# A change to a kernel

A Trainium2 kernel in Tile. Each change is traced through the code before it is run; then its result is given, and at the end why.

## The inputs

From the reference program:

~~~python
D_MODEL = 1024
BATCH = 1
SEQ = 1024
DEPTH = 1
D_RNN = D_MODEL
RNN_HEADS = 8
RNN_BLOCK = D_RNN // RNN_HEADS
RNN_CONV = 4
RG_C = 8.0
ATT_HEADS = 8
HEAD_DIM = 128
ATT_WIDTH = ATT_HEADS * HEAD_DIM
Q_BLOCK = 128
D_FF = 3 * D_MODEL
FFN_CONV = 3
EPS = 1e-6
IN_SPLITS = (D_RNN, D_RNN, ATT_WIDTH, ATT_WIDTH, ATT_WIDTH, D_MODEL, D_MODEL)
D_IN = sum(IN_SPLITS)
kernel_name = "hybrid_rglru_stickbreak_adaln_convffn"
_drawn_inputs = setup_inputs
def setup_inputs(seed: int = 0) -> dict:
    key = jax.random.key(seed)
    ks = jax.random.split(key, 24)
    n = jax.random.normal
    L, D = DEPTH, D_MODEL
    u = jax.random.uniform(ks[10], (L, D_RNN), minval=0.9, maxval=0.999)
    a0 = u ** (1.0 / RG_C)
    lam = jnp.log(a0) - jnp.log1p(-a0)
    return {
        "x": n(ks[0], (BATCH, SEQ, D), jnp.float32),
        "c": n(ks[1], (BATCH, D), jnp.float32),
        "ada_w": n(ks[2], (L, D, 6 * D), jnp.float32) * (0.5 * D ** -0.5),
        "ada_b": n(ks[3], (L, 6 * D), jnp.float32) * 0.01,
        "norm1_g": 1.0 + 0.05 * n(ks[4], (L, D), jnp.float32),
        "w_in": n(ks[5], (L, D, D_IN), jnp.float32) * D ** -0.5,
        "conv_w": n(ks[6], (L, RNN_CONV, D_RNN), jnp.float32) * RNN_CONV ** -0.5,
        "conv_b": n(ks[7], (L, D_RNN), jnp.float32) * 0.01,
        "rg_wa": n(ks[8], (L, RNN_HEADS, RNN_BLOCK, RNN_BLOCK), jnp.float32) * RNN_BLOCK ** -0.5,
        "rg_ba": n(ks[9], (L, D_RNN), jnp.float32) * 0.01,
        "rg_wx": n(ks[11], (L, RNN_HEADS, RNN_BLOCK, RNN_BLOCK), jnp.float32) * RNN_BLOCK ** -0.5,
        "rg_bx": n(ks[12], (L, D_RNN), jnp.float32) * 0.01,
        "rg_lambda": lam.astype(jnp.float32),
        "q_norm_g": 1.0 + 0.05 * n(ks[13], (L, HEAD_DIM), jnp.float32),
        "k_norm_g": 1.0 + 0.05 * n(ks[14], (L, HEAD_DIM), jnp.float32),
        "w_out": n(ks[15], (L, D, D), jnp.float32) * D ** -0.5,
        "norm2_g": 1.0 + 0.05 * n(ks[16], (L, D), jnp.float32),
        "ffn_up": n(ks[17], (L, D, 2 * D_FF), jnp.float32) * D ** -0.5,
        "ffn_conv_w": n(ks[18], (L, FFN_CONV, 2 * D_FF), jnp.float32) * FFN_CONV ** -0.5,
        "ffn_conv_b": n(ks[19], (L, 2 * D_FF), jnp.float32) * 0.01,
        "ffn_down": n(ks[20], (L, D_FF, D), jnp.float32) * D_FF ** -0.5,
    }
def setup_inputs(seed=0):
    import zlib
    import numpy as np
    out = dict(_drawn_inputs(seed))
    spreads = {}
    factors = {'ada_b': 2.856,
     'conv_b': 5.451,
     'rg_ba': 64.0,
     'rg_bx': 25.317,
     'q_norm_g': 8.0,
     'k_norm_g': 8.0,
     'ffn_conv_b': 8.0}
    for name, (base, spread) in spreads.items():
        noise = np.random.default_rng([zlib.crc32(name.encode()), seed]).standard_normal(out[name].shape)
        drawn = base * np.exp(spread * noise) if base else spread * noise
        out[name] = __import__('jax').numpy.asarray(drawn.astype(out[name].dtype))
    for name, factor in factors.items():
        out[name] = (out[name] * factor).astype(out[name].dtype)
    return out
~~~

## The kernel

This version passes the check below. Parts that the changes do not touch are left out, as marked.

~~~python
import math
from contextlib import ExitStack
import concourse.bass as bass
import concourse.tile as tile
from concourse import mybir
from concourse._compat import with_exitstack
from concourse.masks import make_identity
F32 = mybir.dt.float32
F32R = mybir.dt.float32r
I32 = mybir.dt.int32
BF16 = mybir.dt.bfloat16
AF = mybir.ActivationFunctionType
ALU = mybir.AluOpType
P = 128
S = 1024
D = 1024
NB = D // P
H2 = 512
HEADS = 8
DFF = 3072
NF = DFF // P
GRP = 6
EPS = 1e-6
RG_C = 8.0
COLS = [("g1", 8), ("cb", 8), ("ba", 8), ("bx", 8), ("lam", 8), ("g2", 8), ("gq", 1), ("gk", 1), ("cw", 32),
        ("ab", 48), ("fb", 48), ("fw", 144)]
BUFS = {"raw": 2, "wh": 4, "wl": 4, "pre": 4, "beta": 3, "sg": 4}
WHOLE = (5, 7)
AHEAD = 2000
@with_exitstack
def trunk(ctx, tc, x, x_t, c, cols, ada_t, w_in, rg_w, w_out, ffn_up, ffn_down, out):
    nc = tc.nc
    out = out[0]
    mm = nc.tensor.matmul
    act = nc.scalar.activation
    tt = nc.vector.tensor_tensor
    stt = nc.vector.scalar_tensor_tensor
    tsc = nc.vector.tensor_scalar
    cst = ctx.enter_context(tc.tile_pool(name="cst", bufs=1))
    A = ctx.enter_context(tc.tile_pool(name="A", bufs=32))
    B = ctx.enter_context(tc.tile_pool(name="B", bufs=8))
    wstack = ExitStack()
    W = wstack.enter_context(tc.tile_pool(name="W", bufs=2))
    def atile(name):
        return A.tile([P, H2], F32R, tag="a", name=name)
    def btile(name):
        return B.tile([P, S], F32, tag="b", name=name)
    def lo_of(out_, full, hi_):
        return tt(out=out_, in0=full, in1=hi_.bitcast(F32), op=ALU.subtract)
    ident = cst.tile([P, P], F32, name="ident")
    make_identity(nc, ident)
    sel = W.tile([P, 4, P], F32, tag="raw", name="sel").rearrange("p k m -> p (k m)")[:, :256].rearrange("p (a b) -> p a b", a=16)
    nc.gpsimd.memset(sel, 0.0)
    nc.gpsimd.affine_select(out=sel, in_=sel, compare_op=ALU.not_equal, fill=1.0, base=0,
                            pattern=[[1, 16], [-1, 16]], channel_multiplier=0)
    selr = cst.tile([P, 16, 16], F32R, name="selr")
    nc.vector.tensor_copy(selr, sel)
    par = cst.tile([P, sum(k for _, k in COLS)], F32, name="par")
    nc.sync.dma_start(par, cols)
    mod = cst.tile([P, 48], F32, name="mod")
    first, n0 = {}, 0
    for name, k in COLS:
        first[name] = n0
        n0 += k
    def col(name, j=0, k=1):
        return par[:, first[name] + j:first[name] + j + k]
    one = ExitStack()
    pp = one.enter_context(tc.tile_pool(name="m1p", bufs=1, space=bass.MemoryType.PSUM))
    cb = one.enter_context(tc.tile_pool(name="cb", bufs=1)).tile([P, D], F32, name="cb")
    gqs = cst.tile([P, 1], F32, name="gqs")
    def rsqrt(pool, src, p, n, scale, name):
        m = pool.tile([P, n], F32, tag="rs_m", name=name + "m", bufs=1)[:p]
        y = pool.tile([P, n], I32, tag="rs_y", name=name + "y", bufs=1)[:p]
        r = pool.tile([P, n], F32, tag="rs_r", name=name + "r", bufs=1)[:p]
        t = pool.tile([P, n], F32, tag="rs_t", name=name + "t", bufs=1)[:p]
# ... lines 76 to 79 left out
        for _ in range(3):
# ... lines 81 to 87 left out
    s1 = cst.tile([P, NB], F32, name="s1")
    s2 = cst.tile([P, NB], F32, name="s2")
    sp8 = cst.tile([P, NB], F32, name="sp8")
    nsp8 = cst.tile([P, NB], F32, name="nsp8")
    m1 = one.enter_context(tc.tile_pool(name="m1", bufs=1))
    def wsplit(w, j, n, name, ahead=AHEAD, lo_eng=None):
        kk = 4 // n
        parts = []
        with tc.high_priority(offset=ahead):
            for i in range(NB // kk):
                raw = W.tile([P, kk, n * P], F32, tag="raw", name=f"{name}r{i}", bufs=2)
                for b in range(n):
                    nc.sync.dma_start(raw[:, :, b * P:(b + 1) * P], w[j + b, :, kk * i:kk * i + kk, :])
                wh = W.tile([P, kk, n * P], F32R, tag="wh", name=f"{name}h{i}", bufs=4)
                wl = W.tile([P, kk, n * P], F32R, tag="wl", name=f"{name}l{i}", bufs=4)
                nc.scalar.copy(wh, raw)
                (lo_eng or nc.vector).tensor_tensor(out=wl, in0=raw, in1=wh.bitcast(F32), op=ALU.subtract)
                parts.append((wh, wl))
        return parts
    def dot(t, n):
        stt(out=t, in0=t, scalar=1.0, in1=cb, op0=ALU.mult, op1=ALU.mult, accum_out=mod[:, n:n + 1])
    def modulate(t, n):
        dot(t, n)
        tt(out=mod[:, n:n + 1], in0=mod[:, n:n + 1], in1=col("ab", n), op=ALU.add)
    def halves(t, hf):
        return t[:, hf * H2:(hf + 1) * H2]
    def gemm(acc, parts, hi, lo, hfs, ks=range(NB)):
        for k in ks:
            wh, wl = parts[k // 4]
            for i, (w, r) in enumerate(((wh, hi), (wh, lo), (wl, hi))):
                for hf in hfs:
                    mm(acc[hf], w[:, k % 4], r[k][hf], start=(k == 0 and i == 0), stop=(k == NB - 1 and i == 2))
    ab1 = cst.tile([P, NB], F32, name="ab1")
    nc.vector.tensor_scalar_add(ab1, col("ab", 8, 8), 1.0)
    ada_rows = ada_t.rearrange("(n p) k -> n p k", p=P)
    def load_modulation(j):
        if j == 0:
            both = m1.tile([P, 2, D], F32, tag="vh", name="ada0")
            sh, sc = both[:, 0], both[:, 1]
            nc.sync.dma_start(sc, ada_rows[8])
            nc.sync.dma_start(sh, ada_rows[0])
        elif j % 3 < 2:
            both = m1.tile([P, 2, D], F32, tag=("vh", "vl")[j % 3], name=f"ada{j}")
            nc.sync.dma_start(both, ada_t.rearrange("(n p) k -> p n k", p=P)[:, j:j + 9:8, :])
            sh, sc = both[:, 0], both[:, 1]
        else:
            sh = m1.tile([P, D], F32, tag="ah", name=f"ada{j}", bufs=2)
            sc = m1.tile([P, D], F32, tag="al", name=f"ada{8 + j}", bufs=2)
            nc.sync.dma_start(sc, ada_rows[8 + j])
            nc.sync.dma_start(sh, ada_rows[j])
        return sc, sh
    def scale_shift(j, sc, sh):
        if j:
            dot(sc, 8 + j)
        dot(sh, j)
        stt(out=s1[:, j:j + 1], in0=mod[:, 8 + j:9 + j], scalar=ab1[:, j:j + 1], in1=col("g1", j),
            op0=ALU.add, op1=ALU.mult)
        return tt(out=mod[:, j:j + 1], in0=mod[:, j:j + 1], in1=col("ab", j), op=ALU.add)
    def first_split(comp, rtag, htag, ltag, eng):
        parts = []
        for i in range(2):
            raw = (W if rtag == "raw" else m1).tile([P, 4, P], F32, tag=rtag, name=f"w{comp}_0r{i}", bufs=BUFS[rtag])
            nc.sync.dma_start(raw, w_in[comp * NB, :, 4 * i:4 * i + 4, :])
            wh = (W if htag == "wh" else m1).tile([P, 4, P], F32R, tag=htag, name=f"w{comp}_0h{i}", bufs=BUFS[htag])
            wl = (W if ltag == "wl" else m1).tile([P, 4, P], F32R, tag=ltag, name=f"w{comp}_0l{i}", bufs=BUFS[ltag])
            nc.scalar.copy(wh, raw)
            eng.tensor_tensor(out=wl, in0=raw, in1=wh.bitcast(F32), op=ALU.subtract)
            parts.append((wh, wl))
        return parts
    R2 = 32 + NB
    tmp = m1.tile([P, H2], F32, tag="prr", name="sel2f", bufs=4)[:, :NB * R2].rearrange("p (a b) -> p a b", a=NB)
    nc.gpsimd.memset(tmp, 0.0)
    for d in (0, 32):
        nc.gpsimd.affine_select(out=tmp, in_=tmp, compare_op=ALU.not_equal, fill=1.0, base=d,
                                pattern=[[1, NB], [-1, R2]], channel_multiplier=0)
    sel2 = m1.tile([P, H2], F32R, tag="prr", name="sel2", bufs=4)[:, :NB * R2].rearrange("p (a b) -> p a b", a=NB)
    nc.vector.tensor_copy(sel2, tmp)
    er = m1.tile([P, NB, P], F32R, tag="ada", name="er")[:R2]
# ... lines 166 to 168 left out
    eps = cst.tile([P, 1], F32, name="eps")
    nc.gpsimd.memset(eps, EPS)
    xnT = [btile(f"xnT{j}") for j in range(NB)]
    for j in range(NB):
        nc.sync.dma_start(xnT[j], x_t[j * P:(j + 1) * P, :])
    nc.sync.dma_start(cb, c.broadcast_to((P, D)))
    ada0 = load_modulation(0)
    first_w = {3: first_split(3, "raw", "wh", "wl", nc.gpsimd)}
    first_w[2] = first_split(2, "pre", "wh", "wl", nc.gpsimd)
    ada1 = load_modulation(1)
    first_w[6] = first_split(6, "pre", "beta", "sg", nc.gpsimd)
    st = pp.tile([P, H2], F32, tag="st", name="stx")[:R2, :P]
    with tc.high_priority(offset=AHEAD):
        for j in range(NB):
            sq = m1.tile([P, S], F32, tag="y", name=f"sq{j}", bufs=2)
# ... lines 184 to 187 left out
            else:
                sh = m1.tile([P, S], F32R, tag="ah", name=f"sh{j}", bufs=2)
                sl_ = m1.tile([P, S], F32R, tag="al", name=f"sl{j}", bufs=2)
                act(sh, xnT[j], AF.Square)
                if j in (1, 3, 6):
                    act(sq, xnT[j], AF.Square)
                else:
                    eng = nc.gpsimd if j % 2 == 0 else nc.vector
                    eng.tensor_tensor(out=sq, in0=xnT[j], in1=xnT[j], op=ALU.mult)
                lo_of(sl_, sq, sh)
# ... lines 198 to 203 left out
        def small(tag, dt=F32):
            return m1.tile([P, P], dt, tag=tag, name=f"x{tag}")[:R2]
# ... lines 206 to 212 left out
        tt(out=t_, in0=t_, in1=m, op=ALU.mult)
# ... lines 214 to 216 left out
        rbs = m1.tile([P, S], F32, tag="y", name="rbs", bufs=2)
        rb = [pp.tile([P, H2], F32, tag=tag, name=f"rb{tag}") for tag in ("st", "py")]
# ... lines 219 to 224 left out
    first_acc = {comp: [pp.tile([P, H2], F32, tag=tag, name=f"acc{comp}_0_{hf}", bufs=2) for hf in range(2)]
                 for comp, tag in ((3, "acc"), (2, "z"), (6, "tp"))}
    for j in range(NB):
        loaded = ada0 if j == 0 else ada1 if j == 1 else load_modulation(j)
        with ExitStack() as queued:
            for ins in (split_done,) if j == 0 else (after, done) if j == 1 else (los[j - 2], done):
                queued.enter_context(tc.issue_after(ins.ins))
            done = scale_shift(j, *loaded)
        with tc.high_priority(offset=AHEAD):
            if j > 0:
                nc.gpsimd.tensor_tensor(out=xnT[j], in0=xnT[j], in1=rbs, op=ALU.mult)
            for hf in range(2):
                sl = halves(xnT[j], hf)
                hi[j][hf] = atile(f"hh{j}_{hf}")
                lo[j][hf] = atile(f"hl{j}_{hf}")
                for dst in (hi[j][hf], sl):
                    act(dst, sl, AF.Identity, bias=mod[:, j:j + 1], scale=s1[:, j:j + 1])
# ... lines 242 to 247 left out
    tu = cst.tile([P, NB], F32, name="tu")
    ts_ = cst.tile([P, NB], F32, name="ts_")
    tz = cst.tile([P, NB], F32, name="tz")
# ... lines 251 to 254 left out
    tt(out=ts_, in0=ts_, in1=tu, op=ALU.mult)
    tt(out=tz, in0=ts_, in1=ts_, op=ALU.mult)
    nc.vector.memset(tu, 1.0 / 17)
    for m in (15, 13, 11, 9, 7, 5, 3, 1):
        tt(out=tu, in0=tu, in1=tz, op=ALU.mult)
        nc.vector.tensor_scalar_add(tu, tu, 1.0 / m)
    tt(out=tu, in0=tu, in1=ts_, op=ALU.mult)
# ... lines 262 to 267 left out
    dram = ctx.enter_context(tc.tile_pool(name="dr", bufs=1, space=bass.MemoryType.DRAM))
    ybd = dram.tile([HEADS, P, S], F32, name="ybd")
    gts = dram.tile([2, D], F32, name="gts")
    rkd = dram.tile([HEADS, S], F32, name="rkd")
    x2d = dram.tile([NB, P, D], F32, name="x2d")
    h2d = dram.tile([NB, P, H2], F32, name="h2d")
    td = dram.tile([NF, P, S], F32, name="td")
    def proj(comp, h, evac):
        parts = wsplit(w_in, comp * NB + h, 1, f"w{comp}_{h}") if h or comp not in first_acc else None
        for hf in range(2):
            if parts:
                acc = pp.tile([P, H2], F32, tag="acc", name=f"acc{comp}_{h}_{hf}", bufs=2)
                gemm({hf: acc}, parts, hi, lo, (hf,))
            else:
                acc = first_acc[comp][hf]
            with tc.high_priority(offset=AHEAD):
                evac(hf, acc)
    def pre(name):
        return m1.tile([P, H2], F32, tag="pre", name=name, bufs=4)
    def prr(name):
        return m1.tile([P, H2], F32R, tag="prr", name=name, bufs=4)
    def squares(st, base, hf, acc, nm):
        sh, sq, sl_ = prr(f"sh{nm}"), pre(f"sq{nm}"), prr(f"sl{nm}")
        act(sh, acc, AF.Square)
        act(sq, acc, AF.Square)
        lo_of(sl_, sq, sh)
        for s_ in (sh, sl_):
            for t in range(4):
                row = base + 4 * hf + t
                mm(st, selr[:, row], s_[:, t * P:(t + 1) * P], start=(row == 0 and s_ is sh),
                   stop=(row == 15 and s_ is sl_))
    def qk(h):
        st = pp.tile([P, H2], F32, tag="st", name=f"st{h}", bufs=1)[:16, :P]
        kg = [None, None]
        def evac_k(hf, acc):
            kg[hf] = pre(f"kg{h}_{hf}")
            act(kg[hf], acc, AF.Identity, scale=col("gk"))
            squares(st, 0, hf, acc, f"k{h}_{hf}")
        qh = B.tile([P, S], F32R, tag="b", name=f"qh{h}")
        ql = B.tile([P, S], F32R, tag="b", name=f"ql{h}")
        def evac_q(hf, acc):
            act(halves(qh, hf), acc, AF.Identity, scale=gqs)
            stt(out=halves(ql, hf), in0=acc, scalar=gqs, in1=halves(qh, hf).bitcast(F32),
                op0=ALU.mult, op1=ALU.subtract)
            squares(st, 8, hf, acc, f"q{h}_{hf}")
        proj(3, h, evac_k)
        proj(2, h, evac_q)
        with tc.high_priority(offset=AHEAD):
            r16 = rsqrt(m1, st, 16, P, 1.0 / P, f"r{h}")
            ptr = pp.tile([P, H2], F32, tag="st", name=f"rt{h}", bufs=1)[:, :16]
            nc.tensor.transpose(ptr, r16, ident[:16, :16])
            rkq = m1.tile([P, 24], F32, tag="rkq", name=f"rkq{h}", bufs=2)
            nc.vector.tensor_copy(rkq[:, 0:16], ptr)
            nc.vector.tensor_scalar_mul(rkq[:, 16:24], ptr[:, 8:16], -1.0)
            nc.sync.dma_start(rkd[h].rearrange("(t p) -> t p", p=P), r16[:NB])
            kh = B.tile([P, S], F32R, tag="b", name=f"kh{h}")
            kl = B.tile([P, S], F32R, tag="b", name=f"kl{h}")
            for hf in range(2):
                rb = m1.tile([P, H2], F32, tag="prr", name=f"rb{h}_{hf}", bufs=4)
                nc.sync.dma_start(rb, halves(rkd[h:h + 1], hf).broadcast_to((P, H2)))
                tt(out=kg[hf], in0=rb, in1=kg[hf], op=ALU.mult)
                nc.scalar.copy(halves(kh, hf), kg[hf])
                lo_of(halves(kl, hf), kg[hf], halves(kh, hf))
        return qh, ql, kh, kl, rkq
    def values(h):
        parts = wsplit(w_in, 4 * NB + h, 2, f"wv{h}")
        vh = m1.tile([P, NB, 2 * P], F32R, tag="vh", name=f"vh{h}")
        vl = m1.tile([P, NB, 2 * P], F32R, tag="vl", name=f"vl{h}")
        for tq in range(4):
            hf = tq // 2
            acc = pp.tile([P, H2], F32, tag="acc", name=f"accv{h}_{tq}", bufs=2)
            for k in range(NB):
                wh, wl = parts[k // 2]
                for t in range(2):
                    ts_ = slice((tq % 2 * 2 + t) * P, (tq % 2 * 2 + t + 1) * P)
                    for i, (r, w) in enumerate(((hi, wh), (hi, wl), (lo, wh))):
                        mm(acc[:, t * 2 * P:(t + 1) * 2 * P], r[k][hf][:, ts_], w[:, k % 2],
                           start=(k == 0 and i == 0 and t == 0),
# ... lines 346 to 352 left out
    def attention(h, y, qh, ql, kh, kl, rkq, vt):
        vh, vl = vt
        d0 = (h % 2) * P
        for g in range(NB // 2):
            nslab = (2 * g + 5) // 4
            ah = [m1.tile([P, 4, 2, P], F32R, tag="ah", name=f"ah{h}_{g}_{i}", bufs=2) for i in range(nslab)]
            al = [m1.tile([P, 4, 2, P], F32R, tag="al", name=f"al{h}_{g}_{i}", bufs=2) for i in range(nslab)]
            for e in range(2):
# ... lines 361 to 364 left out
                for i in range((qb + 4) // 4 - 1, -1, -1):
# ... lines 366 to 368 left out
                    z = pp.tile([P, H2], F32, tag="z", name=f"z{h}_{qb}_{i}", bufs=2)
# ... lines 370 to 372 left out
                    beta = m1.tile([P, H2], F32, tag="beta", name=f"beta{h}_{qb}_{i}", bufs=3)
                    st = m1.tile([P, H2 + 1], F32, tag="st", name=f"stk{h}_{qb}_{i}", bufs=3)
                    act(st[:, :n], z[:, :n], AF.Sigmoid, scale=rkq[:, 16 + qb:17 + qb])
                    act(beta[:, :n], z[:, :n], AF.Sigmoid, scale=rkq[:, 8 + qb:9 + qb])
                    if last:
                        for part, fill in ((st[:, n - P:n], 1.0), (beta[:, n - P:n], 0.0)):
                            nc.gpsimd.affine_select(out=part, in_=part, compare_op=ALU.is_gt, fill=fill, base=0,
                                                    pattern=[[-1, P]], channel_multiplier=1)
                    if last:
                        nc.gpsimd.memset(st[:, n:n + 1], 1.0)
                    else:
                        nc.gpsimd.tensor_copy(st[:, n:n + 1], right)
                    rev = st[:, 0:n][:, ::-1]
                    nc.vector.tensor_tensor_scan(out=rev, data0=rev, data1=rev,
                                                 initial=1.0 if last else right,
                                                 op0=ALU.mult, op1=ALU.bypass)
                    right = st[:, 0:1]
                    last_tt = tt(out=beta[:, :n], in0=beta[:, :n], in1=st[:, 1:n + 1], op=ALU.mult)
                    nk = n // P
                    tp = pp.tile([P, H2], F32, tag="tp", name=f"tp{h}_{qb}_{i}", bufs=2)
# ... lines 393 to 397 left out
            ada = m1.tile([P, D], F32, tag="ada", name=f"ada{h}_{g}")
            nc.sync.dma_start(ada, ada_rows[16 + 4 * h + g])
            with tc.issue_after(last_tt.ins):
                modulate(ada, 16 + 4 * h + g)
            py = pp.tile([P, H2], F32, tag="py", name=f"py{h}_{g}", bufs=1)
            nkb = 2 * g + 2
            for kb in range(nkb):
                e0 = 1 if kb == 2 * g + 1 else 0
                for i, (vv, aa) in enumerate(((vh, ah), (vh, al), (vl, ah))):
                    mm(py[:, e0 * P:2 * P], vv[:, kb, d0:d0 + P], aa[kb // 4][:, kb % 4, e0:2],
                       start=(kb == 0 and i == 0), stop=(kb == nkb - 1 and i == 2))
            nc.scalar.copy(y[:, 2 * g * P:(2 * g + 2) * P], py[:, :2 * P])
    def gate_b(h):
        sg = []
        def evac_g(hf, acc):
            g = m1.tile([P, H2], F32, tag="sg", name=f"sg{h}_{hf}", bufs=4)
            act(g, acc, AF.Sigmoid)
            sg.append(g)
        proj(6, h, evac_g)
        return sg
    def gate_row(i):
        n = (16, 40)[i]
        ptr = pp.tile([P, H2], F32, tag="st", name=f"gt{i}p", bufs=1)[:NB, :P]
        nc.tensor.transpose(ptr, mod[:, n:n + 8], ident)
        row = m1.tile([P, P], F32, tag="rs_m", name=f"gt{i}r")[:NB]
        nc.vector.tensor_copy(row, ptr)
        nc.sync.dma_start(gts[i].rearrange("(t p) -> t p", p=P), row)
    for h in range(HEADS):
        y = m1.tile([P, S], F32, tag="y", name=f"yb{h}", bufs=2)
        qkh = qk(h)
        if h % 2 == 0:
            sg = gate_b(h)
            vt = values(h)
            attention(h, y, *qkh, vt)
        else:
            attention(h, y, *qkh, vt)
            if h in (3, 7):
                gate_row(h // 7)
            sg = gate_b(h)
        for hf in range(2):
            tt(out=halves(y, hf), in0=halves(y, hf), in1=sg[hf], op=ALU.mult)
        nc.sync.dma_start(ybd[h], y)
    early_ga = []
    for h in range(4):
        early_ga.append(btile(f"ga{h}"))
        proj(5, h, lambda hf, acc: act(halves(early_ga[-1], hf), acc, AF.Sigmoid))
    stt(out=s2, in0=mod[:, 32:40], scalar=1.0, in1=col("g2", 0, 8), op0=ALU.add, op1=ALU.mult)
    one.close()
    banks = ExitStack()
    fps = banks.enter_context(tc.tile_pool(name="fps", bufs=2, space=bass.MemoryType.PSUM))
    def acc_tile(name):
        return fps.tile([P, S], F32, tag="acc", name=name, bufs=3)
    m3 = ctx.enter_context(tc.tile_pool(name="m3", bufs=2, side="right"))
    wo = [[None, None] for _ in range(NB)]
    with ExitStack() as both:
        wo1 = both.enter_context(tc.tile_pool(name="wo1", bufs=1))
        def wo_rows(k, tags=None):
            h_, l_ = [], []
            for hf in range(2):
                raw = W.tile([P, H2], F32, tag="raw", name=f"wor{k}_{hf}", bufs=2)
                nc.sync.dma_start(raw, w_out[k * P:(k + 1) * P, hf * H2:(hf + 1) * H2])
                for lst, nm in ((h_, "h"), (l_, "l")):
                    if tags:
                        tag, n = tags[len(h_) + len(l_)]
                        lst.append(m2.tile([P, H2], F32R, tag=tag, name=f"wo{nm}{k}_{hf}", bufs=n))
                    else:
                        lst.append(wo1.tile([P, H2], F32R, tag=f"wo{nm}{k}_{hf}", name=f"wo{nm}{k}_{hf}"))
                nc.scalar.copy(h_[hf], raw)
                lo_of(l_[hf], raw, h_[hf])
            wo[k] = (h_, l_)
        m2 = both.enter_context(tc.tile_pool(name="m2", bufs=2))
        def proj2(comp, h):
            parts = wsplit(w_in, comp * NB + h, 1, f"w{comp}_{h}")
            acc = acc_tile(f"acc{comp}_{h}")
            gemm([halves(acc, 0), halves(acc, 1)], parts, hi, lo, (0, 1))
            return acc
        def t2(tag, h, hf, dt=F32, bufs=2):
            return m2.tile([P, H2], dt, tag=tag, name=f"{tag}{h}_{hf}", bufs=bufs)
        order = [None]
        def act_next(*args, **kw):
            with tc.issue_after(order[0]) if order[0] is not None else ExitStack():
                order[0] = act(*args, **kw).ins
        def lru_head(h):
            acc = proj2(0, h)
            raw = m2.tile([P, 2, P], F32, tag="rg", name=f"rg{h}")
            nc.sync.dma_start(raw, rg_w[h])
            gh = m2.tile([P, 2, P], F32R, tag="rgh", name=f"rgh{h}")
            gl = m2.tile([P, 2, P], F32R, tag="rgl", name=f"rgl{h}")
            nc.scalar.copy(gh, raw)
            lo_of(gl, raw, gh)
            xcs = []
            with tc.high_priority(offset=AHEAD):
# ... lines 490 to 499 left out
            for hf in range(2):
                xh, xl = t2("xh", h, hf, F32R, 1), t2("xl", h, hf, F32R, 1)
                nc.gpsimd.tensor_scalar(out=xh, in0=xcs[hf], scalar1=1.0, scalar2=None, op0=ALU.mult)
                lo_of(xl, xcs[hf], xh)
                for i, (b, nm, lst) in enumerate((("ba", "r", rs), ("bx", "i", is_))):
                    pg = fps.tile([P, H2], F32, tag="px", name=f"pg{h}_{hf}_{b}", bufs=2)
# ... lines 506 to 518 left out
        def lru_tail(h, rs, is_, ths):
# ... lines 520 to 526 left out
            for hf in range(2):
# ... lines 528 to 530 left out
                nc.vector.tensor_tensor_scan(out=y, data0=as_[hf], data1=is_[hf],
                                             initial=0.0 if hf == 0 else hs[0][:, H2 - 1:H2],
                                             op0=ALU.mult, op1=ALU.add)
                hs.append(y)
            return hs
        def gate(comp, h, func):
            acc = proj2(comp, h)
            gs = []
            for hf in range(2):
                gs.append(t2(f"gate{comp}", h, hf))
                with tc.high_priority(offset=AHEAD):
                    act_next(gs[hf], halves(acc, hf), func)
            return gs
        gt1 = wo1.tile([P, D], F32, name="gt1", bufs=1)
        nc.sync.dma_start(gt1, gts[0:1].broadcast_to((P, D)))
        for h in range(HEADS):
            mix.append(btile(f"mix{h}"))
            nc.sync.dma_start(mix[h], ybd[h])
            head = lru_head(h)
            gelu = gate(1, h, AF.Gelu_apprx_tanh)
            hs = lru_tail(h, *head)
            ga = gate(5, h, AF.Sigmoid) if h >= len(early_ga) else [halves(early_ga[h], hf) for hf in range(2)]
            for g in (gelu, ga):
                for hf in range(2):
# ... lines 555 to 561 left out
        for hf in range(2):
            for k in range(NB):
                mh[k][hf] = atile(f"mh{k}_{hf}")
                ml[k][hf] = atile(f"ml{k}_{hf}")
                nc.scalar.copy(mh[k][hf], halves(mix[k], hf))
                lo_of(ml[k][hf], halves(mix[k], hf), mh[k][hf])
# ... lines 568 to 571 left out
        er4 = m3.tile([4, 4, P], F32R, name="er4", bufs=1)
        nc.vector.tensor_copy(er4, ident[:4, :4].unsqueeze(2).to_broadcast([4, 4, P]))
        x2 = []
        def out_block(t):
            hf, ts_ = t // 4, slice((t % 4) * P, (t % 4 + 1) * P)
            xt = btile(f"x2_{t}")
            nc.sync.dma_start(xt, x[t * P:(t + 1) * P, :])
            acc = acc_tile(f"ao{t}")
            for k in range(NB):
                wh, wl = wo[k]
                for i, (m, w) in enumerate(((mh, wh), (mh, wl), (ml, wh))):
                    for nf in range(2):
                        mm(halves(acc, nf), m[k][hf][:, ts_], w[nf],
                           start=(k == 0 and i == 0), stop=(k == NB - 1 and i == 2))
            for nf in range(2):
                og = m2.tile([P, H2], F32, tag="hs", name=f"og{t}_{nf}")
                tt(out=og, in0=halves(acc, nf), in1=halves(gt1, nf), op=ALU.mult)
                tt(out=halves(xt, nf), in0=og, in1=halves(xt, nf), op=ALU.add)
            x2.append(xt)
            nc.sync.dma_start(x2d[t], xt)
            junk = m2.tile([P, D], BF16, tag="hs", name=f"junk2_{t}")
            ss = m3.tile([P, 1], F32, tag="ss", name=f"ss2_{t}")
            act(junk, xt, AF.Square, accum_out=ss)
            r2 = rsqrt(m3, ss, P, 1, 1.0 / D, f"r2_{t}")
            nc.vector.tensor_copy(r4[hf][:, t % 4:t % 4 + 1], r2)
        r4 = [m3.tile([P, 4], F32, tag="r4", name=f"r4_{hf}") for hf in range(2)]
        def norm_rows(hf):
            pr = fps.tile([P, H2], F32, tag="px", name=f"pr{hf}", bufs=2)[:4, :P]
            nc.tensor.transpose(pr, r4[hf], ident)
            rh = m3.tile([4, P], F32R, tag="rh", name=f"rh{hf}", bufs=1)
            rl = m3.tile([4, P], F32R, tag="rl", name=f"rl{hf}", bufs=1)
            nc.vector.tensor_copy(rh, pr)
            lo_of(rl, pr, rh)
            pb = fps.tile([P, H2], F32, tag="px", name=f"pb{hf}", bufs=2)
            for u in range(4):
                mm(pb[:, u * P:(u + 1) * P], er4[:, u], rh, start=True, stop=False)
                mm(pb[:, u * P:(u + 1) * P], er4[:, u], rl, start=False, stop=True)
            rb2 = m3.tile([P, H2], F32, tag="rb2", name=f"rb2_{hf}", bufs=1)
            nc.scalar.copy(rb2, pb)
            return rb2
        def normed(hf, j, rb2, dst, rounded=None):
            px = fps.tile([P, H2], F32, tag="px", name=f"px2{hf}_{j}", bufs=2)
            for u in range(4):
                nc.tensor.transpose(px[:, u * P:(u + 1) * P], x2[4 * hf + u][:, j * P:(j + 1) * P], ident)
            tt(out=dst, in0=px, in1=rb2, op=ALU.mult)
            sc, sh = s2[:, j:j + 1], mod[:, 24 + j:25 + j]
            if rounded is not None:
                act(rounded, dst, AF.Identity, bias=sh, scale=sc)
            if rounded is None or j % 2 == 0:
                act(dst, dst, AF.Identity, bias=sh, scale=sc)
            else:
                tsc(out=dst, in0=dst, scalar1=sc, scalar2=sh, op0=ALU.mult, op1=ALU.add)
        Bm = {n: ([None] * 4, [None] * 4) for n in range(1, 8)}
        for t in range(4):
            out_block(t)
        rb2 = norm_rows(0)
        for n, j0 in ((1, 0), (2, 4)):
            for i in range(4):
                h_, l_ = atile(f"b{n}h{i}"), atile(f"b{n}l{i}")
                hn = m3.tile([P, H2], F32, tag="hn", name=f"hn0_{j0 + i}")
                normed(0, j0 + i, rb2, hn, h_)
                lo_of(l_, hn, h_)
                nc.sync.dma_start(h2d[j0 + i], hn)
                Bm[n][0][i], Bm[n][1][i] = h_, l_
        for t in range(4, NB):
            out_block(t)
    wstack.close()
    banks.close()
    H = ctx.enter_context(tc.tile_pool(name="H", bufs=24, reuse_waits="tile"))
    F = ctx.enter_context(tc.tile_pool(name="F", bufs=1, reuse_waits="tile"))
    fps = banks.enter_context(tc.tile_pool(name="ups", bufs=2, space=bass.MemoryType.PSUM, reuse_waits="tile"))
    def bank_tile(name):
        return fps.tile([P, H2], F32, tag="q", name=name, bufs=6)
    def htile(name, dt=F32R):
        return H.tile([P, H2], dt, tag="h", name=name)
    def raw_tile(name):
        return F.tile([P, H2], F32, tag="raw", name=name, bufs=11)
    def split(full, h_, l_, eng=None):
        nc.scalar.copy(h_, full)
        (eng or nc.vector).tensor_tensor(out=l_, in0=full, in1=h_.bitcast(F32), op=ALU.subtract)
    EARLY = 4
    ORDER = (1, 6, 5, 2, 7, 3, 4)
    raws, fulls, ups, ys, cs = {}, {}, {}, {}, {}
    def quarter(j, half, name):
        t = raw_tile(name)
        nc.sync.dma_start(t.rearrange("p (k m) -> p k m", k=4), ffn_up[j, :, 4 * half:4 * half + 4, :])
        return t
    def parts_of(f, n, eng=None):
        h_ = F.tile([P, H2], F32R, tag="wh", name=f"uh{f}_{n}", bufs=9)
        l_ = F.tile([P, H2], F32R, tag="wl", name=f"ul{f}_{n}", bufs=9)
        split(fulls[f][n], h_, l_, eng)
        ups[f, n] = h_, l_
    def products_of(f):
        return ORDER if f >= EARLY else tuple(n for n in ORDER if n > 2)
    def load(f):
        if f < NF:
            raws[f] = [quarter(j, half, f"a{i}{half}_{f}") for i, j in ((2, NF + f), (1, f)) for half in range(2)]
    def sums(f, step):
        if f >= NF:
            return
        sub = nc.gpsimd.tensor_tensor
        a21, a22, a11, a12 = raws[f]
        full = fulls.setdefault(f, {1: a11, 2: a12, 4: a22})
        if step == 0:
            full[5] = raw_tile(f"s1_{f}")
            sub(out=full[5], in0=a21, in1=a22, op=ALU.add)
        elif step == 1:
            full[6] = raw_tile(f"s2_{f}")
            sub(out=full[6], in0=full[5], in1=a11, op=ALU.subtract)
        elif step == 2:
            full[7] = a21
            sub(out=a21, in0=a11, in1=a21, op=ALU.subtract)
        else:
            full[3] = raw_tile(f"s4_{f}")
            sub(out=full[3], in0=a12, in1=full[6], op=ALU.subtract)
    def splits(f):
        if f >= NF:
            return []
        return [(lambda n=n: parts_of(f, n, nc.gpsimd if n in (2, 3, 4) else nc.vector)) for n in products_of(f)]
    def product(bank, w, n, first, last):
        for k in range(4):
            ks = slice(k * P, (k + 1) * P)
            for i, (a, b) in enumerate(((0, 0), (0, 1), (1, 0))):
                mm(bank, w[a][:, ks], Bm[n][b][k], start=(first and k == 0 and i == 0),
                   stop=(last and k == 3 and i == 2), skip_group_check=True)
    def early(f, bank):
        ys[f] = btile(f"yg{f}")
        with tc.high_priority(offset=AHEAD):
            fulls[f] = {n: quarter(f, n - 1, f"e{n}_{f}") for n in (1, 2)}
            for n in (1, 2):
                parts_of(f, n)
            del fulls[f]
        product(bank, ups[f, 1], 1, True, False)
        with tc.high_priority(offset=AHEAD):
            nc.scalar.copy(halves(ys[f], 1), bank)
        product(bank, ups[f, 2], 2, False, True)
        with tc.high_priority(offset=AHEAD):
            nc.scalar.copy(halves(ys[f], 0), bank)
    def conv_steps(f):
        if f < 0:
            return [lambda: None] * 7
        def taps(i, d):
            j, y = ((f, ys[f][0]), (NF + f, ys[f][1]))[i]
            if d == 0:
                cs[f, i] = btile(f"c{j}")
                act(cs[f, i], y, AF.Identity, bias=col("fb", j), scale=col("fw", 2 * 48 + j))
            else:
                stt(out=cs[f, i][:, d:], in0=y[:, :S - d], scalar=col("fw", (2 - d) * 48 + j), in1=cs[f, i][:, d:],
                    op0=ALU.mult, op1=ALU.add)
        def step0():
            taps(0, 0)
            taps(0, 1)
            taps(1, 0)
        def step4():
            taps(1, 2)
            act(cs[f, 0], cs[f, 0], AF.Gelu_apprx_tanh)
        def step5():
            tt(out=cs[f, 0], in0=cs[f, 0], in1=cs[f, 1], op=ALU.mult)
            nc.sync.dma_start(td[f], cs[f, 0])
        return [step0, lambda: taps(0, 2), lambda: None, lambda: taps(1, 1), step4, step5, lambda: None]
    def up(f):
        which = products_of(f)
        bank = {}
        if f >= EARLY:
            ys[f] = btile(f"yg{f}"), btile(f"yv{f}")
            bank[1] = bank[2] = bank_tile(f"au{f}_1")
        else:
            ys[f] = ys[f], btile(f"yv{f}")
        yg, yv = ys[f]
# ... lines 741 to 743 left out
        for slot, n in enumerate(ORDER):
            for a, b in ((6, 6), (5, 3), (7, 4)):
                if n == a:
                    bank[a] = bank[b] = bank_tile(f"au{f}_{a}")
            if n in which:
                product(bank[n], ups.pop((f, n)), n, n in (1, 6, 5, 7), n in (2, 6, 3, 4))
            if slot == 0:
                load(f + 2)
                sums(f + 1, 3)
            conv_[slot]()
            upto = -(-len(todo) * (slot + 1) // 7)
            for s_ in todo[done:upto]:
                s_()
            done = upto
            if slot in (3, 4, 5):
                sums(f + 2, slot - 3)
            if n == 1 and n in which:
                nc.scalar.copy(p1, bank[1])
            elif n == 2 and n in which:
                nc.scalar.copy(halves(yg, 0), bank[1])
            elif n == 6:
                tt(out=u, in0=bank[6], in1=p1, op=ALU.add)
            elif n == 5:
                tt(out=v, in0=bank[5], in1=u, op=ALU.add)
            elif n == 7:
                tt(out=v, in0=bank[7], in1=v, op=ALU.add)
            elif n == 3:
                tt(out=p1, in0=bank[5], in1=u, op=ALU.add)
            elif n == 4:
                tt(out=u, in0=bank[7], in1=u, op=ALU.add)
    rb2 = norm_rows(1)
    for f in range(EARLY):
        early(f, bank_tile(f"ae{f}"))
    with tc.high_priority(offset=AHEAD):
        back, second = {}, {}
        for i in range(4):
            for j in (i, 4 + i):
                second[j] = htile(f"n1_{j}", F32)
                normed(1, j, rb2, second[j])
        for i in range(4):
            for j in (i, 4 + i):
                back[j] = raw_tile(f"n0_{j}")
                nc.sync.dma_start(back[j], h2d[j])
            b11, b21, b12, b22 = back[i], back[4 + i], second[i], second[4 + i]
            def keep(n, full, tile_):
                Bm[n][0][i], Bm[n][1][i] = tile_(f"b{n}h{i}"), tile_(f"b{n}l{i}")
                split(full, Bm[n][0][i], Bm[n][1][i])
            t2_ = m3.tile([P, H2], F32, tag="hn", name=f"t2_{i}")
            tt(out=b11, in0=b12, in1=b11, op=ALU.subtract)
            tt(out=t2_, in0=b22, in1=b11, op=ALU.subtract)
            keep(6, t2_, atile)
            keep(5, b11, atile)
            nc.gpsimd.tensor_tensor(out=b12, in0=b22, in1=b12, op=ALU.subtract)
            nc.gpsimd.tensor_tensor(out=b21, in0=b21, in1=t2_, op=ALU.subtract)
            keep(7, b12, htile)
            keep(3, b22, htile)
            keep(4, b21, htile)
    with tc.high_priority(offset=AHEAD):
        load(0)
        load(1)
        for step in range(4):
            sums(0, step)
        for do in splits(0):
            do()
        for step in range(3):
            sums(1, step)
    with tc.manual_schedule():
        for f in range(NF):
            up(f)
        for do in conv_steps(NF - 1):
            do()
    banks.close()
    fps = ctx.enter_context(tc.tile_pool(name="dps", bufs=2, space=bass.MemoryType.PSUM, reuse_waits="tile"))
    gt2 = F.tile([P, D], F32, name="gt2", bufs=1)
    nc.sync.dma_start(gt2, gts[1:2].broadcast_to((P, D)))
    for t in range(NB):
        x2[t] = btile(f"x3_{t}")
        nc.sync.dma_start(x2[t], x2d[t])
    def down_parts(f):
        def two(kind):
            place = f % 9
            if place < 4:
                return atile(f"{kind}h{f}"), atile(f"{kind}l{f}")
            if place < 7:
                return htile(f"{kind}h{f}"), htile(f"{kind}l{f}")
            return tuple(F.tile([P, H2], F32R, tag=tag, name=f"{kind}{tag}{f}", bufs=9) for tag in ("wh", "wl"))
        ts, ds = [], []
        with tc.high_priority(offset=AHEAD):
            for hf in range(2):
                raw = raw_tile(f"tr{f}_{hf}")
                nc.sync.dma_start(raw, td[f][:, hf * H2:(hf + 1) * H2])
                ts.append(two(f"t{hf}"))
                split(raw, *ts[-1])
                raw = raw_tile(f"dr{f}_{hf}")
                nc.sync.dma_start(raw, ffn_down[f * P:(f + 1) * P, hf * H2:(hf + 1) * H2])
                nc.gpsimd.tensor_tensor(out=raw, in0=raw, in1=halves(gt2, hf), op=ALU.mult)
                ds.append(two(f"d{hf}"))
                split(raw, *ds[-1])
        return ts, ds
    def down(group, last):
        for t in range(NB):
            hf, ts_ = t // 4, slice((t % 4) * P, (t % 4 + 1) * P)
            if last and t >= NB - 2:
                parts = [(0,), (1,)]
                acc = [fps.tile([P, H2], F32, tag="px", name=f"ad{t}_{nf}", bufs=2) if t == NB - 1 else
                       halves(acc_tile(f"ad{t}_{nf}"), 0) for nf in range(2)]
            else:
                full = acc_tile(f"ad{t}_{group[0]}")
                acc, parts = [halves(full, 0), halves(full, 1)], [(0, 1)]
            for nfs in parts:
                for fi, f in enumerate(group):
                    ts, ds = dparts[f]
                    for i, (a, w) in enumerate(((0, 0), (0, 1), (1, 0))):
                        for nf in nfs:
                            mm(acc[nf], ts[hf][a][:, ts_], ds[nf][w], start=(fi == 0 and i == 0),
                               stop=(fi == len(group) - 1 and i == 2))
                cs = slice(nfs[0] * H2, (nfs[-1] + 1) * H2)
                with tc.high_priority(offset=AHEAD):
                    tt(out=x2[t][:, cs], in0=full if len(nfs) == 2 else acc[nfs[0]], in1=x2[t][:, cs], op=ALU.add)
                if last:
                    nc.sync.dma_start(out[t * P:(t + 1) * P, cs], x2[t][:, cs])
    dparts = {}
    for g0 in range(0, NF, GRP):
# ... lines 867 to 872 left out
    def blocks(w):
        return w.reshape(NB, P, -1, P).transpose(2, 1, 0, 3)
# ... lines 875 to 891 left out
def kernel(**inputs):
# ... lines 893 to 896 left out
    for name, a in lay_out(inputs).items():
        arrays[f"in_{name}_dram"] = a
        args.append(nc.dram_tensor(f"in_{name}_dram", a.shape, mybir.dt.from_np(a.dtype), kind="ExternalInput").ap())
    args.append(nc.dram_tensor("out_0_dram", (1, S, D), F32, kind="ExternalOutput").ap())
# ... lines 901 to 905 left out
~~~

## The check

Each version is built for the chip and then run in the instruction-level simulator with its race detector on. The run must end, and the outputs must be finite and agree with the reference within bounds. A version can fail by a data race, a semaphore race, a deadlock, NaN or inf, wrong values, a read of memory that it has not written, or a refusal by the build. The simulator fills memory that was never written with NaN and refuses most reads of bytes that still belong to an earlier tile. Tile gives a tile its slot at its first write; tiles of one tag take their slots in the order in which the code first writes them, while other ready work may be reordered; a deadlock over slots is found when the kernel is built. The race detector takes semaphore waits and drains, with what follows from them, as order. Queue order serves between TensorE's matmuls and transposes, except in the row-tile case below; on another engine it does not order a compute instruction's write after an earlier compute instruction's read, whatever the distance. It also counts as data races, when nothing orders them, two engines on one PSUM bank and 32-partition quadrant, reads included; two matmuls from different row tiles of one tiling mode into one bank and quadrant; and two Pool instructions in which different Q7 cores both read or both write the same 16 partitions, the cores being counted from each operand's start partition. A wait on an engine's compute instruction covers its earlier compute instructions. Most reads of SBUF or PSUM bytes last written under another tensor's name are refused, padding included.

## Change 1, to the kernel above

~~~diff
--- before.py
+++ after.py
@@ -39,8 +39,7 @@
     cst = ctx.enter_context(tc.tile_pool(name="cst", bufs=1))
     A = ctx.enter_context(tc.tile_pool(name="A", bufs=32))
     B = ctx.enter_context(tc.tile_pool(name="B", bufs=8))
-    wstack = ExitStack()
-    W = wstack.enter_context(tc.tile_pool(name="W", bufs=2))
+    W = ctx.enter_context(tc.tile_pool(name="W", bufs=2))
     def atile(name):
         return A.tile([P, H2], F32R, tag="a", name=name)
     def btile(name):
@@ -635,7 +634,6 @@
                 Bm[n][0][i], Bm[n][1][i] = h_, l_
         for t in range(4, NB):
             out_block(t)
-    wstack.close()
     banks.close()
     H = ctx.enter_context(tc.tile_pool(name="H", bufs=24, reuse_waits="tile"))
     F = ctx.enter_context(tc.tile_pool(name="F", bufs=1, reuse_waits="tile"))
@@ -644,8 +642,16 @@
         return fps.tile([P, H2], F32, tag="q", name=name, bufs=6)
     def htile(name, dt=F32R):
         return H.tile([P, H2], dt, tag="h", name=name)
+    BOTH = {"raw": (2, 9), "wh": (4, 5), "wl": (4, 5)}
+    taken = dict.fromkeys(BOTH, 0)
+    def f_tile(tag, name, dt=F32R):
+        in_w, in_f = BOTH[tag]
+        n, taken[tag] = taken[tag] % (in_w + in_f), taken[tag] + 1
+        if n < in_w:
+            return W.tile([P, H2], dt, tag=tag, name=name, bufs=in_w)
+        return F.tile([P, H2], dt, tag=tag, name=name, bufs=in_f)
     def raw_tile(name):
-        return F.tile([P, H2], F32, tag="raw", name=name, bufs=11)
+        return f_tile("raw", name, F32)
     def split(full, h_, l_, eng=None):
         nc.scalar.copy(h_, full)
         (eng or nc.vector).tensor_tensor(out=l_, in0=full, in1=h_.bitcast(F32), op=ALU.subtract)
@@ -657,8 +663,7 @@
         nc.sync.dma_start(t.rearrange("p (k m) -> p k m", k=4), ffn_up[j, :, 4 * half:4 * half + 4, :])
         return t
     def parts_of(f, n, eng=None):
-        h_ = F.tile([P, H2], F32R, tag="wh", name=f"uh{f}_{n}", bufs=9)
-        l_ = F.tile([P, H2], F32R, tag="wl", name=f"ul{f}_{n}", bufs=9)
+        h_, l_ = f_tile("wh", f"uh{f}_{n}"), f_tile("wl", f"ul{f}_{n}")
         split(fulls[f][n], h_, l_, eng)
         ups[f, n] = h_, l_
     def products_of(f):
@@ -699,7 +704,7 @@
         with tc.high_priority(offset=AHEAD):
             fulls[f] = {n: quarter(f, n - 1, f"e{n}_{f}") for n in (1, 2)}
             for n in (1, 2):
-                parts_of(f, n)
+                parts_of(f, n, nc.gpsimd)
             del fulls[f]
         product(bank, ups[f, 1], 1, True, False)
         with tc.high_priority(offset=AHEAD):
@@ -775,29 +780,27 @@
     for f in range(EARLY):
         early(f, bank_tile(f"ae{f}"))
     with tc.high_priority(offset=AHEAD):
-        back, second = {}, {}
+        b11, b12, b22 = ([htile(f"n{n}_{i}", F32) for i in range(4)] for n in (11, 12, 22))
+        b21 = [raw_tile(f"n21_{i}") for i in range(4)]
+        def keep(n, i, full, tile_):
+            Bm[n][0][i], Bm[n][1][i] = tile_(f"b{n}h{i}"), tile_(f"b{n}l{i}")
+            split(full, Bm[n][0][i], Bm[n][1][i])
         for i in range(4):
-            for j in (i, 4 + i):
-                second[j] = htile(f"n1_{j}", F32)
-                normed(1, j, rb2, second[j])
+            nc.sync.dma_start(b11[i], h2d[i])
+            nc.sync.dma_start(b21[i], h2d[4 + i])
         for i in range(4):
-            for j in (i, 4 + i):
-                back[j] = raw_tile(f"n0_{j}")
-                nc.sync.dma_start(back[j], h2d[j])
-            b11, b21, b12, b22 = back[i], back[4 + i], second[i], second[4 + i]
-            def keep(n, full, tile_):
-                Bm[n][0][i], Bm[n][1][i] = tile_(f"b{n}h{i}"), tile_(f"b{n}l{i}")
-                split(full, Bm[n][0][i], Bm[n][1][i])
+            normed(1, i, rb2, b12[i])
+            normed(1, 4 + i, rb2, b22[i])
+        for i in range(4):
             t2_ = m3.tile([P, H2], F32, tag="hn", name=f"t2_{i}")
-            tt(out=b11, in0=b12, in1=b11, op=ALU.subtract)
-            tt(out=t2_, in0=b22, in1=b11, op=ALU.subtract)
-            keep(6, t2_, atile)
-            keep(5, b11, atile)
-            nc.gpsimd.tensor_tensor(out=b12, in0=b22, in1=b12, op=ALU.subtract)
-            nc.gpsimd.tensor_tensor(out=b21, in0=b21, in1=t2_, op=ALU.subtract)
-            keep(7, b12, htile)
-            keep(3, b22, htile)
-            keep(4, b21, htile)
+            tt(out=b11[i], in0=b12[i], in1=b11[i], op=ALU.subtract)
+            tt(out=t2_, in0=b22[i], in1=b11[i], op=ALU.subtract)
+            keep(6, i, t2_, atile)
+            nc.gpsimd.tensor_tensor(out=b21[i], in0=b21[i], in1=t2_, op=ALU.subtract)
+            nc.gpsimd.tensor_tensor(out=b12[i], in0=b22[i], in1=b12[i], op=ALU.subtract)
+        for n, full, tile_ in ((5, b11, atile), (7, b12, htile), (3, b22, htile), (4, b21, htile)):
+            for i in range(4):
+                keep(n, i, full[i], tile_)
     with tc.high_priority(offset=AHEAD):
         load(0)
         load(1)
@@ -826,7 +829,7 @@
                 return atile(f"{kind}h{f}"), atile(f"{kind}l{f}")
             if place < 7:
                 return htile(f"{kind}h{f}"), htile(f"{kind}l{f}")
-            return tuple(F.tile([P, H2], F32R, tag=tag, name=f"{kind}{tag}{f}", bufs=9) for tag in ("wh", "wl"))
+            return tuple(f_tile(tag, f"{kind}{tag}{f}") for tag in ("wh", "wl"))
         ts, ds = [], []
         with tc.high_priority(offset=AHEAD):
             for hf in range(2):
~~~

### Trace

1. The diff, hunk by hunk.
 - `W` moves from `wstack` to `ctx`, and `wstack.close()` goes. Tags `raw` (2), `wh` (4) and `wl` (4) therefore live to the end.
 - `BOTH`, `taken` and `f_tile` are new. A counter per tag sends a tile to `W` or to `F`; `raw` becomes 2 + 9, `wh` and `wl` 4 + 5.
 - `raw_tile`, `parts_of` and `down_parts` use `f_tile`.
 - `early` does its low-part subtraction on `nc.gpsimd`.
 - The second-half block holds `b11`, `b12`, `b22` in tag `h` (12 tiles) and `b21` in `raw` (4 tiles). Loads, norms, differences and `keep` calls are reordered.

2. Space. A `W` tile is 512 fp32 = 2 KiB (`[P, kk, n*P]` with `kk*n = 4`), the same as `[P, H2]`. `W` keeps 10 tiles = 20 KiB. `F` loses 2 + 4 + 4 = 10 tiles = 20 KiB. The sum while `F` is open is unchanged. `bufs` per `W` tag agrees with the earlier calls (2, 4, 4), so the tags are consistent.

3. New operands. `parts_of(f, n, nc.gpsimd)` runs a `tensor_tensor` over `raw` and `wh` tiles, all in SBUF; the Trainium skill bars GpSimd from PSUM, and the passing kernel already runs this same subtraction on `nc.gpsimd` (`n in (2, 3, 4)`), so this is legal. The DMA into `b11[i]` is plain F32 DRAM to SBUF. Every `b11`, `b12`, `b21`, `b22` is written (DMA or `normed`) before its first subtraction.

4. Does tag `h` (24 slots) still fit? First writes: `b11` 4, `b12` 4, `b22` 4 = 12. `keep(7)` adds 8, making 20. `keep(3)` takes the last 4, then 4 released by `b11`, whose last reader is `keep(5)`, earlier in code. `keep(4)` takes the `b12` slots (last read in `keep(7)`) and the `b22` slots (last read in `keep(3)`). Each release precedes the need. Tag `a`: `b6` and `b5` take 16 slots beside the 16 of `Bm[1]`, `Bm[2]`, which makes 32 = `bufs`. Both close on those counts.

5. The differences. `b11 = b12 - b11`, `t2_ = b22 - b11`, `b21 = b21 - t2_`, `b12 = b22 - b12` are the old formulas. `t2_` in tag `hn` with 2 slots is read by `keep(6)` and by the `b21` subtraction inside the same trip, so the rotation is free. `b12` is changed only after `b11` has read it. Values stay as they were.

6. Now the raw tiles, in write order, counted by `taken["raw"]`. `early`: 4 × 2 = indices 0 to 7. `b21`: 8 to 11. `load(0)`: 12 to 15. `load(1)`: 16 to 19. `sums(0, ·)`: 20, 21, 22. `sums(1, 0..1)`: 23, 24 (step 2 takes no tile). Then `up(f)` takes seven: `load(f + 2)` at 25 + 7f to 28 + 7f, `sums(f + 1, 3)` at 29 + 7f, `sums(f + 2, 0)` at 30 + 7f, `sums(f + 2, 1)` at 31 + 7f. Index mod 11 equal to 0 or 1 goes to `W`; the rest go to `F`.

7. How many are live when slot 0 of `up(f)` writes `full[3]` of f+1? The splits for f+1 come after it (`conv_[slot]()`, then `todo`; the line that sets `todo` is left out, but `splits(f)` for f = 0 is done ahead and the loop must supply the next). Live for f+1 ≥ `EARLY`: a21, a22, a11, a12, s1, s2 of f+1, which is 6. The four loads of f+2 make 10. The new s4 makes 11. The old single tag had exactly 11 slots taken from one free pool, so the last tile just fitted.

8. Do these 11 divide as 2 and 9? With x = 18 + 7f as the index of a21 of f+1, the live set is x to x+11 without x+4 (s4 of f, already split in `up(f - 1)`). Twelve consecutive indices repeat the residue of x. If x mod 11 is 0 or 1, three live tiles want the two `W` slots. If x+4 has residue 0 or 1, ten want the nine `F` slots.

9. Trips, x mod 11:
 - f=1: 25→3. f=2: 32→10. f=3: 39→6. f=4: 46→2. f=5: 53→9. f=6: 60→5. None is bad.
 - f=7: 67→1. Bad.
 - f=8: 74→8, so x+4 has residue 1. Bad.
 - f=10: 88→0, and f=11: 95→7. Both bad.

10. Trip f=7 in full. a21 of 8 is index 67, residue 1, `W`. a22, a11, a12 are 68 to 70, `F`. s1 and s2 of 8 are 72 and 73, `F`. The loads of 9 are 74, 75, 76 (`F`) and a12 = 77, residue 0, `W`. Then s4 of 8 is 78, residue 1, `W`. Both `W` `raw` slots are held: by a21 of 8 and a12 of 9. One `F` slot is free, but `if n < in_w` forces `W`.

11. When does either holder end? a21 of 8 is `full[7]`; its last readers are the copy and subtraction of `parts_of(8, 7)`, fifth in `ORDER`, in slot 4 of `up(7)`. a12 of 9 is read by s4 of 9 and split in `up(8)`. Both come after the write of s4 of 8 in code, and the loop stands under `tc.manual_schedule()`, which keeps the code's order.

12. Could the engines still untie it, since split 7 writes on ScalarE and VectorE while s4 is a GpSimd instruction? Only if split 7 needs nothing behind s4. The `wl` counter: 8 from `early`, 4 × 5 for f = 0 to 3, 4 × 7 for f = 4 to 7, so f=8 has indices 56 to 62, residues 2 to 8. Split 2 takes index 59 (residue 5, `F`) and split 7 index 60 (residue 6, `F`): the same tag of the same pool. Split 2's low part is on GpSimd (`n in (2, 3, 4)`), queued behind s4. Tiles of one tag are first written in code order, so split 7's low part follows split 2's, which follows s4, which waits for split 7 to release a21. The cycle closes on this reading as well.

13. `wh` and `wl` themselves: tiles are written and consumed in `ORDER`, one popped and one split per slot, so they retire first-in first-out and the 4 + 5 division is harmless. The `wh` and `wl` tiles of `down_parts` wait only for tiles of the `up` loop or of an earlier group, which need nothing later; nothing further is met before step 10.

14. Weighing. The space, operand and value checks close. The fixed index split of `raw` turns a pool that is full with exactly 11 live tiles into two pools that cannot hold those 11 when x mod 11 is 0, 1, 7 or 8. The first such trip is `up(7)`, on every schedule that keeps the code's order, and a slot cycle is found at the build. The forecast is a deadlock over the `W` slots of `raw` at s4 of 8, resting on 11 tiles really being live there, as the printed lines show.

Verdict before the run: it deadlocks (chance of passing: 8 in 100).

### Result

The version deadlocked.

~~~text
DeadlockException: Deadlock detected!
Tile s2_4_10253 (needed by I-10254, InstTensorTensor from kernel.py::685) is waiting for a slot of tag 'raw' of pool 'W' (bufs=2); all of that tag's slots are held by a21_3_10062, s1_4_10232.
If the tiles on a line above must be live at the same time, raise bufs= for their tag or give some of them another tag.
  line 904, in kernel: with tile.TileContext(nc, schedule_with_timeline_sim=True) as tc:
~~~

## Trying a fix

The message stops at `s2_4` in `up(2)`, not at trip 7: step 9 tested only slot 0. By step 6's count `a21_3` (`a22` in `sums`) is index 33, `s1_4` 44, `s2_4` 45; modulo 11 these are 0, 0 and 1, so all go to `W`. `sums(4, 1)` writes `s2_4` in slot 4. `s1_4` is its input, and `a21_3` is `full[4]`, split last in `products_of(3)`, likely in slot 5. Under `manual_schedule` neither slot frees in time. `if n < in_w`, applied to `raw`, sets this off: raw tiles do not retire in index order. A repair must give `raw` 11 interchangeable slots without more space. Only `wh`/`wl` retire suitably during `up`, so they should take all of `W`, its two `raw` slots included.

~~~diff
--- before.py
+++ after.py
@@ -643,14 +643,13 @@
     def htile(name, dt=F32R):
         return H.tile([P, H2], dt, tag="h", name=name)
-    BOTH = {"raw": (2, 9), "wh": (4, 5), "wl": (4, 5)}
-    taken = dict.fromkeys(BOTH, 0)
-    def f_tile(tag, name, dt=F32R):
-        in_w, in_f = BOTH[tag]
-        n, taken[tag] = taken[tag] % (in_w + in_f), taken[tag] + 1
-        if n < in_w:
-            return W.tile([P, H2], dt, tag=tag, name=name, bufs=in_w)
-        return F.tile([P, H2], dt, tag=tag, name=name, bufs=in_f)
+    taken = {"wh": 0, "wl": 0}
+    def f_tile(tag, name):
+        n, taken[tag] = taken[tag] % 9, taken[tag] + 1
+        if n < 5:
+            use, in_w = (tag, 4) if n < 4 else ("raw", 2)
+            return W.tile([P, H2], F32R, tag=use, name=name, bufs=in_w)
+        return F.tile([P, H2], F32R, tag=tag, name=name, bufs=4)
     def raw_tile(name):
-        return f_tile("raw", name, F32)
+        return F.tile([P, H2], F32, tag="raw", name=name, bufs=11)
     def split(full, h_, l_, eng=None):
         nc.scalar.copy(h_, full)
~~~

Raw tiles regain the 11-slot pool with which the loop passed. `F` holds 11 + 4 + 4 = 19 such tiles, as 9 + 5 + 5 did, so space is unchanged. Each ninth `wh`/`wl` pair fills `W`'s two `raw` slots; pairs retire in `ORDER`. In `down_parts` the `wh` and `wl` tiles of f = 16 and 17 wait only for the `up` loop or group 6 to 11, which need nothing later. The remaining risk is a hidden second fault in the second-half block or the prefetches. Chance of passing: 85 in 100.

The patched version passed the check.

The run confirms that `raw` in one pool, with `wh` and `wl` over `W` and `F`, builds and passes; the patched version was not run on a chip. The patch cures the fault, giving up only `raw` tiles in `W`. "must give `raw` 11" is unproven: in step 7's case split 1, though after s4 in the code, frees a11 from ScalarE and VectorE, not from the queue of s4. Slot 5 is a reading of the left-out `todo` line.

## Why change 1 failed

A tile can take a slot of its own tag in its own pool alone, and `taken[tag] % (in_w + in_f)` picks the pool by count, not by which slot is free. Split 4's subtraction, moreover, is on `nc.gpsimd`, behind the waiting write on the same queue. Before the change one pool of 11 protected these lines: any freed slot served the next tile. The rule comes from the message and the stated slot order.

On a chip. The build stops while the instructions are being ordered, so no program exists and nothing reaches a chip.

The trace in hindsight. The forecast of a deadlock was right. Step 6 decided it, by counting the `raw` indices; steps 8 to 10 found the mechanism, pools that cannot lend each other slots. Step 9, "None is bad", tested only the s4 writes. Step 13, "nothing further is met before step 10": the write of `s2_4` comes first. Its "one popped and one split per slot" also fails for f below `EARLY`, where only five products are taken in seven slots. Step 14, "The first such trip is `up(7)`": it is `up(2)`, and the waiting tile is not s4 of 8. The cycle of steps 10 to 12 was not reached, so it is not run. Steps 7, 10 and 11 rested on the left-out `todo` line. The patched version passed with 11 slots for `raw` in one pool, which shows that 11 are enough, not that all are needed. The result settles that the build finds the cycle.

To carry over. When a change spreads one tag's tiles over two pools by a running count, test every write in the loop, not only the fullest point: for each index, in either pool, find the holders of the slots it may take, their last readers, and whether these need the waiting write or are queued behind it.
